# A change to a kernel

A Trainium2 kernel in raw Bass. Each change is traced through the code before it is run; then its result is given, and at the end why.

## The inputs

From the reference program:

~~~python
D_MODEL = 1024
BATCH = 1
SEQ = 256
DEPTH = 2
GLA_HEADS = 4
GLA_DK = 64
GLA_DV = 128
GLA_KEY = GLA_HEADS * GLA_DK
GLA_VAL = GLA_HEADS * GLA_DV
GATE_RANK = 16
GATE_NORMALIZER = 16.0
CHUNK = 64
CONV_CH = 512
CONV_WIDTH = 31
MIX_WIDTH = GLA_VAL + CONV_CH
IN_COLS = 2 * GLA_KEY + 2 * GLA_VAL + GATE_RANK + 2 * CONV_CH
D_FF = 2816
N_EXPERTS = 8
TOP_K = 2
N_DENSE = (DEPTH + 1) // 2
N_MOE = DEPTH // 2
EPS = 1e-6
kernel_name = "hybrid_gla_conformer_moe_trunk"
_drawn_inputs = setup_inputs
def setup_inputs(seed: int = 0) -> dict:
    key = jax.random.key(seed)
    ks = jax.random.split(key, 24)
    f32 = jnp.float32
    nrm = lambda k, s, sc: jax.random.normal(k, s, f32) * sc
    D = D_MODEL
    return {
        "x": jax.random.normal(ks[0], (BATCH, SEQ, D), f32),
        "ln1_w": 1.0 + nrm(ks[1], (DEPTH, D), 0.02),
        "w_in": nrm(ks[2], (DEPTH, D, IN_COLS), D ** -0.5),
        "w_gate_up": nrm(ks[3], (DEPTH, GATE_RANK, GLA_KEY), GATE_RANK ** -0.5),
        "b_gate": nrm(ks[4], (DEPTH, GLA_KEY), 0.1),
        "gla_norm_w": 1.0 + nrm(ks[5], (DEPTH, GLA_DV), 0.02),
        "conv_w": nrm(ks[6], (DEPTH, CONV_WIDTH, CONV_CH), CONV_WIDTH ** -0.5),
        "conv_b": nrm(ks[7], (DEPTH, CONV_CH), 0.02),
        "cn_w": 1.0 + nrm(ks[8], (DEPTH, CONV_CH), 0.02),
        "cn_b": nrm(ks[9], (DEPTH, CONV_CH), 0.02),
        "w_out": nrm(ks[10], (DEPTH, MIX_WIDTH, D), MIX_WIDTH ** -0.5),
        "ln2_w": 1.0 + nrm(ks[11], (DEPTH, D), 0.02),
        "wd_gate": nrm(ks[12], (N_DENSE, D, D_FF), D ** -0.5),
        "wd_up": nrm(ks[13], (N_DENSE, D, D_FF), D ** -0.5),
        "wd_down": nrm(ks[14], (N_DENSE, D_FF, D), D_FF ** -0.5),
        "w_router": nrm(ks[15], (N_MOE, D, N_EXPERTS), D ** -0.5),
        "we_gate": nrm(ks[16], (N_MOE, N_EXPERTS, D, D_FF), D ** -0.5),
        "we_up": nrm(ks[17], (N_MOE, N_EXPERTS, D, D_FF), D ** -0.5),
        "we_down": nrm(ks[18], (N_MOE, N_EXPERTS, D_FF, D), D_FF ** -0.5),
        "final_norm_w": 1.0 + nrm(ks[19], (D,), 0.02),
    }
def setup_inputs(seed=0):
    import zlib
    import numpy as np
    out = dict(_drawn_inputs(seed))
    spreads = {}
    factors = {}
    for name, (base, spread) in spreads.items():
        noise = np.random.default_rng([zlib.crc32(name.encode()), seed]).standard_normal(out[name].shape)
        drawn = base * np.exp(spread * noise) if base else spread * noise
        out[name] = __import__('jax').numpy.asarray(drawn.astype(out[name].dtype))
    for name, factor in factors.items():
        out[name] = (out[name] * factor).astype(out[name].dtype)
    return out
~~~

## The kernel

This version passes the check below. Parts that the changes do not touch are left out, as marked.

~~~python
from contextlib import ExitStack
import concourse.bass as bass
from concourse import mybir
F32 = mybir.dt.float32
F32R = mybir.dt.float32r
I32 = mybir.dt.int32
U8 = mybir.dt.uint8
ALU = mybir.AluOpType
ACT = mybir.ActivationFunctionType
AX = mybir.AxisListType.X
P = 128
UNIT = 2048
# ... lines 13 to 17 left out
def trunk(nc, x, ln1_w, w_in, w_gate_up, b_gate, gla_norm_w, conv_w, conv_b, cn_w, cn_b, w_out,
          ln2_w, wd_gate, wd_up, wd_down, w_router, we_gate, we_up, we_down, final_norm_w, out):
    _, T, D = x.shape
    L, _, IN_COLS = w_in.shape
    RANK, KEY = w_gate_up.shape[1:]
    DV = gla_norm_w.shape[1]
    TAPS, CH = conv_w.shape[1:]
    VAL = w_out.shape[1] - CH
    HEADS = VAL // DV
    DK = KEY // HEADS
    FF = wd_gate.shape[2]
    NE = w_router.shape[2]
    TT, KD, CT, KT = T // P, D // P, CH // P, KEY // P
    HALF = D // 2
    assert (T, D, DK, DV, KEY, L) == (256, 1024, 64, P, 256, 2) and FF % 512 == 256 and NE == 8
# ... lines 33 to 35 left out
    IN_AT = {"Q": 0, "K": KEY, "CA0": OFF_CA, "CB0": OFF_CB, "CA1": OFF_CA + 256, "CB1": OFF_CB + 256,
# ... lines 37 to 79 left out
    with ctx:
        def sem(name):
            return ctx.enter_context(nc.semaphore(name))
        def on(stack):
            return lambda name, shape, dt=F32: stack.enter_context(nc.sbuf_tensor(name, shape, dt))
# ... lines 85 to 95 left out
        t_hi, t_lo = t_both[:, 0], t_both[:, 1]
        lnw = sb("lnw", [P, D])
        ident = sb("ident", [P, P])
# ... lines 99 to 102 left out
        NPV = KT + 3 * CT + 1
        pv = sb("pv", [P, L * NPV])
# ... lines 105 to 137 left out
        o_sq = qk[:].rearrange("p a k t -> p (a k t)")
# ... lines 139 to 156 left out
        o_ss = sm("o_ss", [P, TT * HEADS])
# ... lines 158 to 171 left out
        xs_hi, y_hi = (t_hi.rearrange("p a b -> p (a b)")[:, D * k:D * (k + 1)] for k in range(2))
        xs_lo, y_lo = (t_lo.rearrange("p a b -> p (a b)")[:, D * k:D * (k + 1)] for k in range(2))
# ... lines 174 to 188 left out
        before = se("before", [P, P])
# ... lines 190 to 194 left out
        WBS = ctx.enter_context(nc.psum_tensor("WBS", [P, 4, 512], F32))
        WB = [WBS[:, i, :] for i in range(4)]
# ... lines 197 to 227 left out
        o_done, o_squared, o_summed, o_rooted, o_inverted, og_ready, o_gated, o_turned, mix_hi, mix_lo = (sem(s) for s in (
            "o_done", "o_squared", "o_summed", "o_rooted", "o_inverted", "og_ready", "o_gated", "o_turned", "mix_hi", "mix_lo"))
# ... lines 230 to 259 left out
        PV_BG, PV_CB, PV_CW, PV_CBB, PV_GN = 0, KT, KT + CT, KT + 2 * CT, KT + 3 * CT
        def param(l, at0, count, k=0):
            return slice(L * at0 + count * l + k, L * at0 + count * l + k + 1)
# ... lines 263 to 270 left out
        def in_bank(name):
            return YB[:, 2 + "QK".index(name), :] if name in "QK" else WB[IN_BANK[name]]
        def turn_bank(j, q):
            return WB[TURN_BANKS[j][q]]
# ... lines 275 to 283 left out
        def conv_operand(i):
            if i == 0:
                return shift_w[:]
            return t_mem[:, i - 1, HEADS * T:(HEADS + CT) * T].rearrange("p (q b v j) -> p q b v j", q=QS, b=4, v=2)
        def conv_bank(l, i):
            return WB[[3, 2, 3][i] if len(ON_PE[l]) == 3 else [3, 2][i]]
# ... lines 290 to 295 left out
        def _(sp):
            def small():
                sp.dma_start(tap_rows[0:2 * TAPS * L, :], conv_w[:, :, 0:2 * P].rearrange("l w (c p) -> (l w) c p", p=P)).then_inc(rows_ready, 16)
                for src, at0, k in ((b_gate, PV_BG, KT), (conv_b, PV_CB, CT), (cn_w, PV_CW, CT), (cn_b, PV_CBB, CT), (gla_norm_w, PV_GN, 1)):
# ... lines 300 to 312 left out
            def load_mixer(l):
                for j, name in enumerate(ORDER[l]):
                    c0 = IN_AT[name]
                    load(BASE[l] + j, w_in[l, :, c0:c0 + 256].rearrange("(k p) c -> p k c", p=P), 8)
# ... lines 317 to 338 left out
            def load_expert(e, item):
                for u, (what, c, part) in enumerate(plan):
# ... lines 341 to 345 left out
                    else:
                        w = wg_v if what == "gate" else wu_v
                        if u in LAST_UNITS:
                            ks = slice(4 * LAST_UNITS.index(u), 4 * LAST_UNITS.index(u) + 4)
# ... lines 350 to 370 left out
        def _(pool):
# ... lines 372 to 376 left out
            step(pool.memset(ident[:], 0.0))
            step(pool.affine_select(out=ident[:], in_=ident[:], compare_op=ALU.not_equal, fill=1.0, base=0,
# ... lines 379 to 391 left out
            for n, s in enumerate(LEVELS[1:]):
# ... lines 393 to 400 left out
                else:
                    step(pool.tensor_copy(mask_f[:, n, :], ident[:]))
# ... lines 403 to 483 left out
        def _(act):
            def hi(n, item=None):
# ... lines 486 to 495 left out
                act.activation(w_hi[:, hi_slot(n, item), :], raw[slot][:], ACT.Copy).then_inc(hi_ready, 1)
# ... lines 497 to 504 left out
            def turned(j, t):
                for g in range(2):
                    q = 2 * t + g
                    act.wait_ge(h_turned, 4 * j + q + 1)
                    act.activation(t_hi[:, 4 * g:4 * g + 4, P * t:P * (t + 1)], turn_bank(j, q).rearrange("p (k t) -> p k t", k=4),
                                   ACT.Copy).then_inc(t_hi_ready, 1)
# ... lines 511 to 518 left out
            def mixer(l):
# ... lines 520 to 526 left out
                    else:
                        act.activation(Dif, Dif, ACT.Exp, scale=1.0 / 16.0).then_inc(decay_ready, 1)
                def v_half(g):
                    if l:
                        after_unit(number_of(l, "V1"))
                        dst, src = v[:, g, :], in_bank(f"V{g}")
                    else:
                        after_unit(number_of(l, f"V{g}"))
                        dst, src = v[:, :, 256 * g:256 * (g + 1)], in_bank(f"V{g}").rearrange("p (t c) -> p t c", t=TT)
                    act.activation(dst, src, ACT.Copy).then_inc(v_ready, 1)
                def coarse(n):
                    act.wait_ge(level_done, 9 * l + n + 1)
                    if l and n == 1:
                        act.wait_ge(zeros_stored, 16 * 2 * TT)
                    s = LEVELS[n]
                    for r in range(2):
                        bank = YB[:, 2 * (n % 2) + r, :]
                        if n == 0:
                            act.activation(attx[:, r].rearrange("p a i -> p (a i)"), bank[:, 0:2 * P], ACT.Copy).then_inc(coarse_read, 1)
                            continue
                        for p0 in range(0, P, 2 * s):
                            act.activation(att[p0:p0 + s, r, :, p0 + s:p0 + 2 * s],
                                           bank.rearrange("p (a i) -> p a i", i=P)[p0:p0 + s, :, p0 // 2:p0 // 2 + s],
                                           ACT.Copy).then_inc(coarse_read, 1)
                def conv_gate(g):
                    after_unit(number_of(l, f"CB{g}"))
                    if g or l:
                        act.wait_ge(cu_ready, 2 * l + g)
                    if g == 0 and l:
                        act.wait_ge(c_silu, CT * l)
                    act.activation(cgate, in_bank(f"CB{g}").rearrange("p (c t) -> p c t", c=2),
                                   ACT.Sigmoid).then_inc(cgate_ready, 1)
                def q_k():
                    after_unit(number_of(l, "Q"))
                    act.activation(qk[:, 1].rearrange("p k t -> p (k t)"), in_bank("Q"), ACT.Copy, scale=DK ** -0.5).then_inc(qk_ready, 1)
                    after_unit(number_of(l, "K"))
                    act.activation(qk[:, 0].rearrange("p k t -> p (k t)"), in_bank("K"), ACT.Copy).then_inc(qk_ready, 1)
                    act.wait_ge(pads_ready, 3 * (l + 1) + 1)
                def gates():
                    act.wait_ge(level_done, 9 * l + 7)
                    after_unit(number_of(l, "G1"))
                    for t in range(TT):
                        act.activation(og[:, 512 * t:512 * (t + 1)], in_bank(f"G{t}"), ACT.Silu).then_inc(og_ready, 1)
                def head_squares():
                    act.wait_ge(o_done, l + 1)
                    for t in range(TT):
                        act.activation(o_sq[:, 512 * t:512 * (t + 1)], WB[t], ACT.Square).then_inc(o_squared, 1)
                def head_roots():
                    act.wait_ge(o_summed, TT * (l + 1))
                    act.activation(o_ss[:], o_ss[:], ACT.Sqrt, scale=1.0 / DV, bias=eps[:]).then_inc(o_rooted, 1)
                def head_hi():
                    act.wait_ge(o_turned, l + 1)
                    for g in range(2):
                        act.activation(t_hi[:, 2 * g:2 * g + 2, :].rearrange("p h t -> p (h t)"), WB[g], ACT.Copy,
                                       scale=pv[:, param(l, PV_GN, 1)]).then_inc(mix_hi, 1)
                def place(i):
                    act.wait_ge(conv_grouped, GROUPS_BEFORE[l] + i + 1)
                    c = ON_PE[l][i]
                    for h_ in range(2):
                        for j in range(2):
                            rows = slice(64 * h_ + 32 * j, 64 * h_ + 32 * (j + 1))
                            act.activation(acc[rows, c, :], conv_bank(l, i)[64 * j:64 * j + 32, T * h_:T * (h_ + 1)], ACT.Identity,
                                           bias=pv[rows, param(l, PV_CB, CT, c)]).then_inc(conv_placed, 1)
                if l:
                    hi(b + 4)
                    hi(b + 5)
                preload(ACT.Exp)
                if l == 0:
                    act.wait_ge(params_ready, 1)
                act.wait_ge(logit_done, l + 1)
                for k in range(KT):
                    act.activation(Difs[:, 0, k, :], YB[:, 1, T * k:T * (k + 1)], ACT.Abs,
                                   bias=pv[:, param(l, PV_BG, KT, k)]).then_inc(gate_abs, 1)
                act.wait_ge(gate_abs, KT * (l + 1))
                act.activation(Difs[:, 0], Difs[:, 0], ACT.Exp, scale=-1.0).then_inc(gate_exp, 1)
                act.wait_ge(gate_exp, l + 1)
                act.activation(Difs[:, 0], Difs[:, 0], ACT.Ln, bias=1.0).then_inc(gate_ln, 1)
                if l:
                    hi(b + 6)
                else:
                    hi(b + 3)
                    hi(b + 4)
                    hi(b + 5)
                if l == 0:
                    preload(ACT.Sigmoid)
                    conv_gate(0)
                    preload(ACT.Exp)
                    decays(0)
                    decays(1)
                    hi(b + 6)
                    hi(b + 7)
                    q_k()
                    v_half(0)
                    decays(2)
                    hi(b + 8)
                    v_half(1)
                    coarse(0)
                    hi(b + 9)
                    decays(3)
                    coarse(1)
                    hi(b + 10)
                    decays(4)
                    coarse(2)
                    hi(b + 11)
                    preload(ACT.Sigmoid)
# ... lines 632 to 690 left out
                for t in range(TT):
                    tok = slice(P * t, P * (t + 1))
                    act.wait_ge(c_varied, TT * l + t + 1)
                    act.activation(c_rms[:, tok], WB[SQUARE_BANK[t]][:, 0:P], ACT.Sqrt, scale=1.0 / CH, bias=eps[:]).then_inc(c_rooted, 1)
                preload(ACT.Silu)
                for t in range(TT):
                    act.wait_ge(c_scaled, TT * l + t + 1)
                    for c in range(CT):
                        act.activation(by_tile[t][:, c, :], acc[:, c, P * t:P * (t + 1)], ACT.Silu,
                                       scale=pv[:, param(l, PV_CW, CT, c)], bias=pv[:, param(l, PV_CBB, CT, c)]).then_inc(c_silu, 1)
                    act.wait_ge(c_silu, CT * (TT * l + t + 1))
                    act.activation(t_hi[:, HEADS:HEADS + CT, P * t:P * (t + 1)], by_tile[t], ACT.Copy).then_inc(c_hi, 1)
# ... lines 703 to 711 left out
            act.activation(w_hi[:, hi_slot(0), 0:UNIT // 2], raw[0][:, 0:UNIT // 2], ACT.Copy).then_inc(first_half_hi, 1)
            turned(0, 0)
            act.wait_ge(raw_ready[0], 16)
            act.activation(w_hi[:, hi_slot(0), UNIT // 2:], raw[0][:, UNIT // 2:], ACT.Copy).then_inc(hi_ready, 1)
            turned(0, 1)
            act.wait_ge(gr_ready, 16 * L)
            for l in range(L):
                act.activation(gr_hi[:, l], gr_raw[:, l], ACT.Copy).then_inc(small_hi, 1)
# ... lines 720 to 733 left out
            def dense_turn(c, n_free):
# ... lines 735 to 740 left out
                act.activation(dT_hi[:, c % 2].rearrange("p f t -> p (f t)"), YB[:, 0, :] if c == 0 else dact[:], ACT.Copy).then_inc(dT_hi_ready, 1)
# ... lines 742 to 765 left out
            for g in range(2):
                act.wait_ge(gathered, g + 1)
                act.activation(xs_hi[:, 4 * g:4 * g + 4, :], YB[:, 2 + g, :].rearrange("p (k j) -> p k j", k=4), ACT.Copy).then_inc(
                    [xs_half_ready, xs_hi_ready][g], 1)
            def xs_half(g, count):
                act.wait_ge(xg_turned, count)
                act.activation(xs_hi[:, 4 * g:4 * g + 4, :], WB[2 * g].rearrange("p (k j) -> p k j", k=4), ACT.Copy).then_inc(
                    [xs_half_ready, xs_hi_ready][g], 1)
            def y_part():
                act.activation(y_hi, YB[:, 0:2, :].rearrange("p a c -> p (a c)"), ACT.Copy, scale=slot_gate[:]).then_inc(y_hi_ready, 1)
            def expert(i, prev, stored=True):
                preload(ACT.Silu)
                for u in range(N_FF):
                    if u >= 2:
                        hi(MOE0 + u, i)
                    if u == 2 and prev is not None:
                        act.wait_ge(unit_used, i * N_FF + MOE0)
                        if stored:
                            if prev >= 2:
                                act.wait_ge(y_stored, 16 * (prev - 1))
                            act.activation(h[:, prev % 2, :], YB[:, 0:2, :].rearrange("p a c -> p (a c)"), ACT.Copy,
# ... lines 787 to 793 left out
                    for c in range(EC):
                        if TURN[c] + LATER_BY[c] == u:
                            act.wait_ge(eT_done, i * EC + (c + 1))
                            w = 4 if c < EC - 1 else 2
                            act.activation(eT_hi[:, 0:w, :], YB[:, 3, 0:P * w].rearrange("p (f t) -> p f t", f=w), ACT.Copy).then_inc(eT_hi_ready, 1)
                        if GATE_END[c] + LATER_BY[c] == u:
# ... lines 800 to 802 left out
                            act.activation(eg[:, 0:w], WB[c % 2][:, 0:w], ACT.Silu).then_inc(egate_ready, 1)
# ... lines 804 to 817 left out
            for half in range(2):
# ... lines 819 to 822 left out
                act.activation(y_hi[:, HALF * half:HALF * (half + 1)], YB[:, half, :], ACT.Copy, scale=slot_gate[:]).then_inc(end_hi, 1)
# ... lines 824 to 829 left out
            act.activation(h[:, 1, HALF:], h[:, 1, HALF:], ACT.Copy, scale=rstd[:, 1:2]).then_inc(normed, 1)
        @block.vector
        def _(dve):
# ... lines 833 to 839 left out
            def lo_half(n, part):
                slot, _ = slot_use(n)
                cols = slice(1024 * part, 1024 * (part + 1))
# ... lines 843 to 846 left out
            def normalize(j, t):
# ... lines 848 to 860 left out
                for half in range(2):
                    cs = slice(HALF * half, HALF * (half + 1))
                    dve.scalar_tensor_tensor(out=h[:, t, cs], in0=X[:, t, cs], scalar=rstd[:, t:t + 1], in1=weights[:, cs],
                                             op0=ALU.mult, op1=ALU.mult).then_inc([front_normed, normed][half], 1)
            def turned(j, t):
                for g in range(2):
                    q = 2 * t + g
                    dst = (slice(None), slice(4 * g, 4 * g + 4), slice(P * t, P * (t + 1)))
                    dve.wait_ge(t_hi_ready, 4 * j + q + 1)
                    dve.tensor_tensor(t_lo[dst], turn_bank(j, q).rearrange("p (k t) -> p k t", k=4), t_hi[dst].bitcast(F32),
# ... lines 871 to 904 left out
            def mixer(l):
# ... lines 906 to 911 left out
                def add_ahead(i):
                    c = ON_PE[l][i]
                    for h_ in range(2):
                        for j in range(2):
                            dve.wait_ge(conv_placed, 4 * (GROUPS_BEFORE[l] + i) + 2 * h_ + j + 1)
                            rows = slice(64 * h_ + 32 * j, 64 * h_ + 32 * (j + 1))
# ... lines 918 to 933 left out
                def conv(count):
                    for chain, c, w in DVE_CONV[l][done[0]:done[0] + count]:
                        dst = acc_odd[:] if chain != c else acc[:, c, :]
                        before_it = len([1 for a, _, k in DVE_CONV[l] if a == chain and k < w])
                        if w == 0:
                            dve.wait_ge(cu_ready, 2 * l + c // 2 + 1)
                            dve.tensor_scalar(dst, cu[:, c, 0:T], taps[:, l, 0, c:c + 1],
                                              pv[:, param(l, PV_CB, CT, c)], ALU.mult, ALU.add).then_inc(conv_step[chain], 1)
                        elif before_it == 0:
                            dve.tensor_scalar(dst, cu[:, c, w:w + T], taps[:, l, w, c:c + 1], None, ALU.mult).then_inc(conv_step[chain], 1)
                        else:
                            dve.wait_ge(conv_step[chain], STEPS_BEFORE[chain][l] + before_it)
                            dve.scalar_tensor_tensor(out=dst, in0=cu[:, c, w:w + T], scalar=taps[:, l, w, c:c + 1],
                                                     in1=dst, op0=ALU.mult, op1=ALU.add).then_inc(conv_step[chain], 1)
                    done[0] += count
                def differences(n):
                    s = LEVELS[n]
                    Dif = Difs[:, n % 2]
                    if n == 0:
                        dve.wait_ge(cum_ready, l + 1)
                    if n >= 2:
                        dve.wait_ge(qkE_ready, 8 * l + n - 1)
                    if s == P:
                        dve.tensor_tensor(Dif[:, :, 0:P], cum[:, :, P - 1:P].broadcast_to([P, KT, P]), cum[:, :, 0:P],
                                          ALU.subtract).then_inc(dif_ready, 1)
                        return
                    nb = KT * T // (2 * s)
                    blocks = cum[:].rearrange("p k (b s) -> p (k b) s", s=2 * s)
                    dst = Dif.rearrange("p k (b s) -> p (k b) s", s=2 * s)
                    ref = blocks[:, :, s - 1:s].broadcast_to([P, nb, s])
                    dve.tensor_tensor(dst[:, :, 0:s], ref, blocks[:, :, 0:s], ALU.subtract)
                    dve.tensor_tensor(dst[:, :, s:], blocks[:, :, s:], ref, ALU.subtract).then_inc(dif_ready, 1)
                def halves(a, step, s):
                    return bass.AP(a.tensor, a.offset, [list(a.ap[0]), [step + s, 2], [2 * s, KT * T // (2 * s)], [1, s]])
                def decayed(n):
                    s = LEVELS[n]
                    dve.wait_ge(decay_ready, 8 * l + n + 1)
                    if n == 0:
                        dve.wait_ge(qk_ready, 2 * (l + 1))
                    if n >= 2:
                        dve.wait_ge(level_done, 9 * l + n - 1)
                    dve.tensor_tensor(halves(qkE[n % 2], KT * T, s), halves(qk[:], KT * T, s), halves(Difs[:, n % 2], 0, s),
                                      ALU.mult).then_inc(qkE_ready, 1)
                def head_sums(t):
                    dve.wait_ge(o_squared, TT * l + t + 1)
                    dve.tensor_reduce(o_ss[:, HEADS * t:HEADS * (t + 1)], o_sq[:, 512 * t:512 * (t + 1)].rearrange("p (a c) -> p a c", c=DV),
                                      AX, ALU.add).then_inc(o_summed, 1)
                def head_gates():
                    dve.wait_ge(o_rooted, l + 1)
                    dve.reciprocal(o_ss[:], o_ss[:]).then_inc(o_inverted, 1)
                    dve.wait_ge(o_inverted, l + 1)
                    dve.wait_ge(og_ready, 2 * (l + 1))
                    for t in range(TT):
                        for hd in range(HEADS):
                            a = HEADS * t + hd
# ... lines 989 to 995 stand in the diff
                                             in0=WB[g], scalar=pv[:, param(l, PV_GN, 1)],
                                             in1=t_hi[:, 2 * g:2 * g + 2, :].rearrange("p h t -> p (h t)").bitcast(F32),
                                             op0=ALU.mult, op1=ALU.subtract).then_inc(mix_lo, 1)
                def level_read_out(n):
                    dve.wait_ge(level_done, 9 * l + n + 1)
                    if n == COARSE:
                        dve.wait_ge(coarse_read, COARSE_READS[-1] * (l + 1))
                    else:
                        dve.wait_ge(level_read, FINE * l + n - COARSE)
                    bank, s = 2 * (n % 2), LEVELS[n]
                    dst, mask = att[:].rearrange("p r a i -> p (r a) i"), masks[:, n - 1:n, :].broadcast_to([P, 4 * TT, P])
                    src = YB[:, bank:bank + 2, :].rearrange("p r (a i) -> p (r a) i", i=P)
                    if s:
                        dst, mask = (a.rearrange("p q (b w) -> p q b w", w=2 * s)[:, :, :, s:] for a in (dst, mask))
                        src = src[:, :, 0:P // 2].rearrange("p q (b w) -> p q b w", w=s)
                    dve.copy_predicated(dst, mask, src).then_inc(level_read, 1)
                if l:
                    lo(b + 4)
                if l == 0:
                    dve.wait_ge(turned_rows, 2)
                    pv_at = L * TAPS * 2
                    dve.tensor_copy(taps[:].rearrange("p l w c -> p (l w c)"), YB[:, 2, 0:pv_at])
                    ln_at = pv_at + L * NPV
                    dve.wait_ge(small_ready, 16 * 3)
                    dve.tensor_tensor(rt[:], rt_raw[:], YB[:, 2, ln_at:ln_at + KD].unsqueeze(2).broadcast_to([P, KD, NE]),
                                      ALU.mult).then_inc(router_ready, 1)
                    dve.tensor_copy(pv[:], YB[:, 2, pv_at:pv_at + L * NPV]).then_inc(params_ready, 1)
                if l == 0:
                    dve.wait_ge(router_ready, 1)
                dve.wait_ge(gr_done, l + 1)
                dve.tensor_copy(gr_t, YB[0:2 * RANK, 0, 0:T]).then_inc(gr_copied, 1)
                if l == 0:
                    dve.tensor_reduce(ident4[:], ident[:].rearrange("p (s j) -> p j s", s=4), AX, ALU.add).then_inc(ident4_ready, 1)
                lo(b + 5 if l else b + 2)
                dve.wait_ge(logit_done, l + 1)
                dve.wait_ge(gate_abs, KT * (l + 1))
                for k in range(KT):
                    ins = dve.tensor_scalar(cum[:, k, :], YB[:, 1, T * k:T * (k + 1)], pv[:, param(l, PV_BG, KT, k)], 0.0,
                                            ALU.add, ALU.min)
                ins.then_inc(gate_min, 1)
                dve.wait_ge(gate_ln, l + 1)
                dve.wait_ge(gate_min, l + 1)
                dve.tensor_tensor(cum[:], cum[:], Difs[:, 0], ALU.subtract).then_inc(gate_sub, 1)
                dve.wait_ge(gate_sub, l + 1)
                if l == 0:
                    dve.wait_ge(pool_step, 4)
                for k in range(KT):
                    for t in range(TT):
                        c = cum[:, k, P * t:P * (t + 1)]
                        ins = dve.tensor_tensor_scan(c, ones[:], c, 0.0, ALU.mult, ALU.add)
                ins.then_inc(cum_ready, 1)
                if l == 0:
                    lo(b + 3)
                differences(0)
                differences(1)
                if l == 0:
# ... lines 1052 to 1095 left out
                    head_lo(0)
                    head_lo(1)
# ... lines 1098 to 1100 left out
                else:
# ... lines 1102 to 1140 left out
                    head_lo(0)
                    head_lo(1)
# ... lines 1143 to 1147 left out
                for t in range(TT):
                    tok = slice(P * t, P * (t + 1))
                    dve.wait_ge(c_summed, TT * l + t + 1)
                    dve.scalar_tensor_tensor(out=acc[:, :, tok], in0=WB[SUM_BANK[t]][:, 0:P].unsqueeze(1).broadcast_to([P, CT, P]),
                                             scalar=-1.0 / CH, in1=acc[:, :, tok], op0=ALU.mult, op1=ALU.add).then_inc(c_centred, 1)
                lo_half(b + 12, 1)
                for t in range(TT):
                    tok = slice(P * t, P * (t + 1))
                    dve.wait_ge(c_rooted, TT * l + t + 1)
                    dve.reciprocal(c_rms[:, tok], c_rms[:, tok]).then_inc(c_inverted, 1)
                    dve.wait_ge(c_inverted, TT * l + t + 1)
                    dve.tensor_tensor(acc[:, :, tok], acc[:, :, tok], c_rms[:, tok].unsqueeze(1).broadcast_to([P, CT, P]),
                                      ALU.mult).then_inc(c_scaled, 1)
                lo_half(b + 13, 0)
                for t in range(TT):
                    tok = slice(P * t, P * (t + 1))
                    dve.wait_ge(c_hi, TT * l + t + 1)
                    dve.tensor_tensor(t_lo[:, HEADS:HEADS + CT, tok], c_sq.rearrange("p (c t) -> p c t", c=CT)[:, :, tok],
                                      t_hi[:, HEADS:HEADS + CT, tok].bitcast(F32), ALU.subtract).then_inc(c_lo, 1)
# ... lines 1167 to 1175 left out
            for half, made, ready in ((0, first_half_hi, first_half_lo), (1, hi_ready, lo_ready)):
                if half:
                    turned(0, 0)
                part = slice(UNIT // 2 * half, UNIT // 2 * (half + 1))
# ... lines 1180 to 1196 left out
            def dense_act(c, n):
# ... lines 1198 to 1205 left out
                up = WB[0] if c == CHUNKS - 1 else dact[:]
# ... lines 1207 to 1271 left out
            def normalize_half(half):
                cs = slice(HALF * half, HALF * (half + 1))
# ... lines 1274 to 1351 left out
            def xs_part(count):
                for g, ready in enumerate((xs_half_ready, xs_hi_ready)):
                    half = slice(4 * g, 4 * g + 4)
                    dve.wait_ge(ready, count)
                    dve.tensor_tensor(xs_lo[:, half, :], WB[2 * g].rearrange("p (k j) -> p k j", k=4),
# ... lines 1357 to 1363 left out
            for g, ready in enumerate((xs_half_ready, xs_hi_ready)):
                half = slice(4 * g, 4 * g + 4)
# ... lines 1366 to 1369 left out
            dve.tensor_copy(picked[:], WB[1][:, 0:3]).then_inc(picked_ready, 1)
            dve.tensor_copy(mark_r[:, :, 0], mark[:, :, 0])
            dve.wait_ge(counts_done, 1)
            step(dve.tensor_scalar(over[:, 0, :], WB[2][:, 0:NE], float(P), None, ALU.is_gt))
            dve.memset(started[:, 0:1], 0.0).then_inc(eact_ready, 1)
            dve.memset(started[:, 1:2], 0.0).then_inc(quad_added, 1)
            def sum_rows(piece):
                t, rank, half = piece // 4, piece // 2 % 2, piece % 2
                cs = slice(HALF * half, HALF * (half + 1))
# ... lines 1379 to 1408 left out
            def expert(i, prev, stored=True):
                for u in range(N_FF):
# ... lines 1411 to 1421 left out
                    for c in range(EC):
# ... lines 1423 to 1427 left out
                        if UP_END[c] + LATER_BY[c] == u:
# ... lines 1429 to 1431 left out
                            up = WB[2 + c % 2][:, 0:w] if c < EC - 1 else WB[c % 2][:, w:2 * w]
# ... lines 1433 to 1456 left out
            for half in range(2):
                cols = slice(HALF * half, HALF * (half + 1))
# ... lines 1459 to 1461 left out
            for n, r in enumerate((0, 1, 2, 3)):
# ... lines 1463 to 1465 left out
                dve.tensor_tensor(dst, dst, WB[r], ALU.add).then_inc(quad_added, 1)
# ... lines 1467 to 1475 left out
        def _(pe):
# ... lines 1477 to 1484 left out
            def channels_unit(n, bank, between=None):
                hi, lo = (w.rearrange("p (k c) -> p k c", k=KD) for w in unit(n))
                for f in range(2):
# ... lines 1488 to 1490 left out
                    for k in range(KD):
                        cols = slice(P * f, P * (f + 1))
                        pe.matmul(dst, lo[:, k, cols], t_hi[:, k, :], start=(k == 0), stop=False)
                        pe.matmul(dst, hi[:, k, cols], t_hi[:, k, :], start=False, stop=False)
                        ins = pe.matmul(dst, hi[:, k, cols], t_lo[:, k, :], start=False, stop=(k == KD - 1))
                ins.then_inc(unit_used, 1)
            def dense_unit(n, banks):
# ... lines 1498 to 1501 left out
                for f in range(2):
                    for k in range(KD):
                        ins = pe.matmul(banks[:, f, 0:T], lo[:, k, P * f:P * (f + 1)], t_hi[:, k, :], start=False, stop=(k == KD - 1))
                ins.then_inc(unit_used, 1)
            def narrow(dst, both, j):
                for k in range(KD):
# ... lines 1508 to 1510 left out
                    pe.matmul(dst, small, t_hi[:, k, :], start=(k == 0), stop=False)
                    ins = pe.matmul(dst, small, t_lo[:, k, :], start=False, stop=(k == KD - 1))
                return ins
            def tokens_half(n, bank, t, j=None, within=None):
# ... lines 1515 to 1519 left out
                for k in range(KD):
# ... lines 1521 to 1525 left out
                    tok = slice(P * t, P * (t + 1))
# ... lines 1527 to 1530 left out
                    pe.matmul(dst, t_hi[:, k, tok], hi[:, k, :], start=(k == 0), stop=False)
                    pe.matmul(dst, t_hi[:, k, tok], lo[:, k, :], start=False, stop=False)
                    ins = pe.matmul(dst, t_lo[:, k, tok], hi[:, k, :], start=False, stop=(k == KD - 1))
                if t == TT - 1:
                    ins.then_inc(unit_used, 1)
            def tokens_pair(n, bank, t, j=None, within=None):
# ... lines 1537 to 1542 left out
                for k in range(KD):
                    tok = slice(P * t, P * (t + 1))
# ... lines 1545 to 1548 left out
                    pe.matmul(dst, t_hi[:, k, tok], hi[:, :, k, :], start=(k == 0), stop=False)
                    pe.matmul(dst, t_hi[:, k, tok], lo[:, :, k, :], start=False, stop=False)
                    ins = pe.matmul(dst, t_lo[:, k, tok], hi[:, :, k, :], start=False, stop=(k == KD - 1))
# ... lines 1552 to 1556 left out
            def down_half(n, a_hi, a_lo, k0, t, first=False, last=False, between=None):
                hi, lo = (w.rearrange("p (k c) -> p k c", k=2) for w in unit(n))
                tok = slice(P * t, P * (t + 1))
                for k in range(2):
                    if k and between is not None:
                        between()
                    for a, w, s, e in ((a_hi, hi, True, False), (a_hi, lo, False, False), (a_lo, hi, False, True)):
                        for half in range(2):
                            ins = pe.matmul(YB[:, 2 * t + half, :], a[:, k0 + k, tok], w[:, k, HALF * half:HALF * (half + 1)],
# ... lines 1566 to 1570 left out
            def down_unit(n, a_hi, a_lo, k0, first, between=None, late=None):
                hi, lo = (w.rearrange("p (k c) -> p k c", k=2) for w in unit(n))
                for k in range(2):
                    for t in range(TT):
                        tok = slice(P * t, P * (t + 1))
# ... lines 1576 to 1579 left out
                        for a, w, s in ((a_hi, hi, True), (a_hi, lo, False), (a_lo, hi, False)):
                            for half in range(2):
                                ins = pe.matmul(YB[:, 2 * t + half, :], a[:, k0 + k, tok], w[:, k, HALF * half:HALF * (half + 1)],
# ... lines 1583 to 1613 left out
            def turn_x(t, halves):
                for g in halves:
# ... lines 1616 to 1619 left out
                    for k in range(4):
                        c0 = P * (4 * g + k)
                        ins = pe.transpose(turn_bank(3, 2 * t + g)[:, P * k:P * (k + 1)], X[:, t, c0:c0 + P], ident[:])
# ... lines 1623 to 1633 left out
            def turn_h(j, t):
                for g in range(2):
# ... lines 1636 to 1639 left out
                    for k in range(4):
                        ins = pe.transpose(turn_bank(j, q)[:, P * k:P * (k + 1)], h[:, t, P * (4 * g + k):P * (4 * g + k + 1)], ident[:])
# ... lines 1642 to 1645 left out
            def mixer(l):
                b = BASE[l]
                def gate_logits():
                    pe.wait_ge(gr_copied, l + 1)
                    for k in range(KT):
                        ins = pe.matmul(YB[:, 1, T * k:T * (k + 1)], wgu[:, l, P * k:P * (k + 1)], gr_t, start=True, stop=True)
                    ins.then_inc(logit_done, 1)
                def channels(name, **more):
                    channels_unit(number_of(l, name), in_bank(name), **more)
                def tokens(name):
                    tokens_unit(number_of(l, name), in_bank(name))
                def tokens_tile(name, t, j=None, within=None):
                    tokens_half(number_of(l, name), in_bank(name), t, j, within)
                done = [0]
                def conv(count):
                    for i, c, h_, q in PE_CONV[l][done[0]:done[0] + count]:
                        if done[0] == 0:
                            pe.wait_ge(v_ready, 2 * (l + 1))
                        if done[0] % (2 * QS) == 0:
                            if c == 1:
                                pe.wait_ge(shifted_ready[0], 16 * 16 * (FIRST_BEFORE[l] + 1))
                            else:
                                pe.wait_ge(shifted_ready[1], 16 * 16 * (l + 1))
                            pe.wait_ge(shift_w_ready, GROUPS_BEFORE[l] + i + 1)
                            if i == 2:
                                pe.wait_ge(conv_placed, 4 * (GROUPS_BEFORE[l] + 1))
                                pe.wait_ge(conv_added, 4 * (GROUPS_BEFORE[l] + 1))
                        for j in range(2):
                            ins = pe.matmul(conv_bank(l, i)[64 * j:64 * (j + 1), T * h_:T * (h_ + 1)],
                                            conv_operand(i)[:, q, 2 * h_ + j].rearrange("p v j -> p (v j)"),
                                            shifted[:, 4 * (c - 1) + 2 * h_ + j, 4 * q:4 * q + T],
                                            start=(q == 0), stop=(q == QS - 1))
                        done[0] += 1
                        if done[0] % (2 * QS) == 0:
                            ins.then_inc(conv_grouped, 1)
                def gates_tile(t):
                    if t:
                        pe.wait_ge(cu_ready, 2 * (l + 1))
                    else:
                        pe.wait_ge(v_ready, 2 * l + 1)
                    tokens_pair(number_of(l, "G0"), in_bank(f"G{t}"), t)
                def heads():
                    pe.wait_ge(coarse_read, COARSE_READS[-1] * (l + 1))
                    pe.wait_ge(level_read, FINE * (l + 1))
                    pe.wait_ge(og_ready, 2 * (l + 1))
                    pe.wait_ge(v_ready, 2 * (l + 1))
                    for hd in range(HEADS):
                        hp, r = divmod(hd, 2)
                        vs = slice(DV * hd, DV * (hd + 1))
                        pe.matmul(WB[0][:, vs], att[:, r, hp, :], v[:, 0, vs], start=True, stop=True)
                        pe.matmul(WB[1][:, vs], attx[:, r, hp, :], v[:, 0, vs], start=True, stop=False)
# ... lines 1697 to 1705 stand in the diff
                    ins.then_inc(o_turned, 1)
                def level(n):
                    if n == 0:
                        pe.wait_ge(qk_ready, 2 * (l + 1))
                    if n < 8:
                        pe.wait_ge(qkE_ready, 8 * l + n + 1)
                        src = qkE[n % 2]
                    else:
                        src = qk
                    if 2 <= n < COARSE + 2:
                        pe.wait_ge(coarse_read, COARSE_READS[-1] * l + COARSE_READS[n - 2])
                    elif n >= 2:
                        pe.wait_ge(level_read, FINE * l + n - 1 - COARSE)
                    if n == 0:
                        pairs = [(hp, hp, slice(0, P), slice(P, T)) for hp in range(2)]
                    else:
                        pairs = [(2 * t + hp, hp, slice(P * t, P * (t + 1)), slice(P * t, P * (t + 1))) for t in range(TT) for hp in range(2)]
                    for place, hp, js, is_ in pairs:
                        for r in range(2):
                            rows = slice(DK * r, DK * (r + 1))
                            bank = YB[:, 2 * (n % 2) + r, :]
                            queries, width = src[rows, 1, hp, is_], P
                            if 1 <= n < 8:
                                queries, width = queries.rearrange("p (b w) -> p b w", w=2 * LEVELS[n])[:, :, LEVELS[n]:], P // 2
                            ins = pe.matmul(bank[:, P * place:P * place + width], src[rows, 0, hp, js], queries, start=True, stop=True)
                    ins.then_inc(level_done, 1)
                if l == 0:
                    def unread_ones(count):
                        for _ in range(count):
                            pe.matmul(YB[:, 0, 0:P], ident[:], ones[:], start=True, stop=True)
                    unread_ones(2)
                    pe.wait_ge(first_lnw_ready, 16)
                    pe.transpose(YB[:, 1, 0:KD], lnw[0:KD, 0:P], ident[0:KD, 0:KD]).then_inc(first_lnw_turned, 1)
                    unread_ones(1)
                    pe.wait_ge(first_lnw_columns, 1)
                    for k in range(KD):
                        ins = pe.transpose(YB[:, 2 + k // 4, P * (k % 4):P * (k % 4 + 1)], lnw[:, P + k:P + k + 1].broadcast_to([P, P]), ident[:])
                    ins.then_inc(first_lnw_spread, 1)
                    unread_ones(3)
                    turn_h(0, 0)
                    unread_ones(4)
                    turn_h(0, 1)
                    unread_ones(3)
                if l:
                    tokens_pair(number_of(l, "V0"), in_bank("V0"), 0, 2, within=lambda: turn_h(2, 1))
                else:
                    tokens_tile("V0", 0, 0)
                if l == 0:
                    pe.wait_ge(small_hi, L)
                    pe.wait_ge(small_lo, L)
                narrow(YB[0:2 * RANK, 0, 0:T], gr_both[:, l], 2 * l).then_inc(gr_done, 1)
                if l == 0:
# ... lines 1758 to 1792 left out
                pe.wait_ge(mix_hi, 2 * (l + 1))
                pe.wait_ge(mix_lo, 2 * (l + 1))
                def channel_sums(g):
                    pe.wait_ge(acc_summed, 2 * l + g + 1)
                    for t in range(TT):
                        ins = pe.matmul(WB[SUM_BANK[t]][:, 0:P], ones[:], acc_sum[:, g, P * t:P * (t + 1)], start=(g == 0), stop=(g == 1))
                        if g:
                            ins.then_inc(c_summed, 1)
                down_unit(b + N_IN, t_hi, t_lo, 0, True, between=lambda: channel_sums(0), late=lambda: channel_sums(1))
                for t in range(TT):
                    pe.wait_ge(c_squared, TT * l + t + 1)
                    for c in range(CT):
                        ins = pe.matmul(WB[SQUARE_BANK[t]][:, 0:P], ones[:], c_sq[:, T * c + P * t:T * c + P * (t + 1)],
                                        start=(c == 0), stop=(c == CT - 1))
                    ins.then_inc(c_varied, 1)
                down_unit(b + N_IN + 1, t_hi, t_lo, 2, False)
                last_two(2 * l + 1, b + N_IN + 2, [(t_hi, t_lo, HEADS), (t_hi, t_lo, HEADS + 2)])
            def turn_params():
                pe.wait_ge(rows_ready, 16 * 7)
                at0 = 0
                for rows, n in ((tap_rows[:], L * TAPS * 2), (pv_rows[:], L * NPV + KD)):
                    pe.transpose(YB[:, 2, at0:at0 + n], rows[0:n, :], ident[0:n, 0:n]).then_inc(turned_rows, 1)
                    at0 += n
            def turn_shift_rows():
                pe.wait_ge(shift_rows_ready, 16 * L * QS * 2)
                n = 24 * QS
                for l in range(L):
                    ins = pe.transpose(YB[:, 3, n * l:n * (l + 1)], shift_rows[0:n, l, :], ident[0:n, 0:n])
# ... lines 1821 to 1824 left out
            tokens_pair(n, WB[0], 0, 1, within=lambda: turn_h(1, 1))
            tokens_pair(n, WB[1], 1, 1)
            n += 2
            for c in range(1, CHUNKS):
# ... lines 1829 to 1831 left out
                if c == 1:
                    pe.wait_ge(added, TT)
                    pe.wait_ge(dact_ready, 1)
                    for f in range(2):
                        for t in range(TT):
                            ins = pe.transpose(YB[:, 0, T * f + P * t:T * f + P * (t + 1)],
                                               dact[:, 256 * t + P * f:256 * t + P * (f + 1)], ident[:])
# ... lines 1839 to 1845 left out
                else:
                    channels_unit(n + 1, WB[0])
# ... lines 1848 to 1855 left out
            def unread(count):
                hi, _ = unit(MOE0, 0)
                for _ in range(count):
                    pe.matmul(WB[0], hi[:, 0:P], hi[:, 0:512], start=True, stop=True)
# ... lines 1860 to 1871 left out
            pe.matmul(WB[2][:, 0:NE], ones[:], ch[:, 0, :], start=True, stop=False)
            pe.matmul(WB[2][:, 0:NE], ones[:], ch[:, 1, :], start=False, stop=True).then_inc(counts_done, 1)
            unread(3)
            def gather(g, bank):
                for k in range(4):
                    cs = slice(P * (4 * g + k), P * (4 * g + k + 1))
# ... lines 1878 to 1880 left out
            def scatter(r, bank):
                t, half = divmod(r, 2)
                cs = slice(HALF * half, HALF * (half + 1))
                tok = slice(P * t, P * (t + 1))
                pe.matmul(bank, selT[:, tok], y_hi[:, cs], start=True, stop=False)
                pe.matmul(bank, selT[:, tok], y_lo[:, cs], start=False, stop=True).then_inc(scattered, 1)
# ... lines 1887 to 1897 left out
            for t in range(TT):
                ins = pe.matmul(WB[1][:, 0:3], sel[:, t, :].bitcast(F32), mark[:, t, :], start=(t == 0), stop=(t == TT - 1))
            ins.then_inc(selT_done, 1)
            def expert(i, prev, stored=True):
                for u, (what, c, part) in enumerate(plan):
# ... lines 1903 to 1906 left out
                    if what != "down":
                        k0 = 4 * (LAST_UNITS.index(u) if u in LAST_UNITS else part)
                        hi, lo = (w.rearrange("p (k c) -> p k c", k=4) for w in (hi, lo))
                        bank = WB[(0 if what == "gate" or u in LAST_UNITS else 2) + c % 2]
# ... lines 1911 to 1944 left out
                    if u in TURN:
                        tc = TURN.index(u)
                        pe.wait_ge(eact_ready, i * EC + (tc + 2))
                        for f in range(4 if tc < EC - 1 else 2):
                            ins = pe.transpose(YB[:, 3, P * f:P * (f + 1)], eact[:, P * f:P * (f + 1)], ident[:])
# ... lines 1950 to 1956 left out
                    if u == LAST_UNITS[0]:
                        pe.wait_ge(xg_ready, i * 16 + 16)
                        for g in range(2):
                            for k in range(4):
                                ins = pe.transpose(WB[2 * g][:, P * k:P * (k + 1)], xg[:, P * (4 * g + k):P * (4 * g + k + 1)], ident[:])
# ... lines 1962 to 1970 left out
            for half in range(2):
                pe.wait_ge(end_hi, half + 1)
                pe.wait_ge(end_lo, half + 1)
                for t in range(TT):
                    scatter(2 * t + half, WB[2 * t + half])
# ... lines 1976 to 1991 left out
~~~

## The check

Each version is built for the chip and then run in the instruction-level simulator with its race detector on. The run must end, and the outputs must be finite and agree with the reference within bounds. A version can fail by a data race, a semaphore race, a deadlock, NaN or inf, wrong values, a read of memory that it has not written, or a refusal by the build. The simulator fills memory that was never written with NaN and refuses most reads of bytes that still belong to an earlier tile.

## Change 1, to the kernel above

~~~diff
--- before.py
+++ after.py
@@ -989,7 +989,7 @@
                             gate = og.rearrange("p (t g c) -> p g t c", g=2, t=TT)[:, hd // 2, t, DV * (hd % 2):DV * (hd % 2 + 1)]
                             ins = dve.scalar_tensor_tensor(out=o_sq[:, DV * a:DV * (a + 1)], in0=WB[t][:, DV * hd:DV * (hd + 1)],
                                                            scalar=o_ss[:, a:a + 1], in1=gate, op0=ALU.mult, op1=ALU.mult)
-                    ins.then_inc(o_gated, 1)
+                        ins.then_inc(o_gated, 1)
                 def head_lo(g):
                     dve.wait_ge(mix_hi, 2 * l + g + 1)
                     dve.scalar_tensor_tensor(out=t_lo[:, 2 * g:2 * g + 2, :].rearrange("p h t -> p (h t)"),
@@ -1697,9 +1697,9 @@
                         ins = pe.matmul(WB[1][:, vs], att[:, r, 2 + hp, :], v[:, 1, vs], start=False, stop=True)
                     ins.then_inc(o_done, 1)
                 def turn_heads():
-                    pe.wait_ge(o_gated, l + 1)
-                    for hd in range(HEADS):
-                        for t in range(TT):
+                    for t in range(TT):
+                        pe.wait_ge(o_gated, TT * l + t + 1)
+                        for hd in range(HEADS):
                             a = HEADS * t + hd
                             c0 = T * (hd % 2) + P * t
                             ins = pe.transpose(WB[hd // 2][:, c0:c0 + P], o_sq[:, DV * a:DV * (a + 1)], ident[:])
~~~

### Trace

1. The hunks.
 - Hunk 1, `head_gates` on the Vector engine: `ins.then_inc(o_gated, 1)` moves from the indent of `for t` to the indent of `for hd`, so it sits inside the `t` loop. It touches `o_gated`, `o_sq` and `WB[t]`.
 - Hunk 2, `turn_heads` on the Tensor engine: the loops swap to `t` outside and `hd` inside. The wait becomes `pe.wait_ge(o_gated, TT * l + t + 1)`, once per `t`. It touches `o_sq`, `ident` and the destination `WB[hd // 2]`.

2. Counts of `o_gated`. TT = 256 / 128 = 2 and HEADS = 4. For each `t` the inner loop ends with `ins` bound to the op of hd = 3, and that op carries one increment. Layer 0 gives 1 (after t = 0) and 2 (after t = 1); layer 1 gives 3 and 4. The waits are 2*0+0+1 = 1, then 2; in layer 1 they are 3, then 4. Every wait has a matching increment from a single engine. Whether an unprinted line also uses `o_gated` cannot be seen. No hang or semaphore race arises from the printed counts.

3. Does a wait of 1 cover all of tile 0's `o_sq`? The transposes for t = 0 read `o_sq[:, DV*a : DV*(a+1)]` with a = 0..3, columns 0 to 511. The gating ops for t = 0 write the same a = 0..3. The increment is on the fourth op. The Trainium skill's PSUM page calls the Vector engine's queue strict FIFO, so the fourth completion stands after the first three. The source operand is covered.

4. The last increment. `ins.then_inc(o_turned, 1)` stays after both loops, and `ins` is now the transpose t = 1, hd = 3, in either order the last issued. Matmuls complete in program order, so `head_hi`, which waits `o_turned, l + 1`, still sees all eight transposes. That part holds.

5. What is in the destination banks when the first transposes run? `heads` writes tile 0's outputs into `WB[0][:, vs]` and tile 1's outputs into `WB[1][:, vs]`, with `vs` covering columns 0 to 511 over the four heads. `head_gates` reads `in0=WB[t][:, DV * hd:DV * (hd + 1)]`. So the t = 1 gating reads all of `WB[1]`: hd = 0 reads columns 0:128, hd = 1 reads 128:256, hd = 2 reads 256:384, hd = 3 reads 384:512.

6. Where do the t = 0 transposes write? The bank is `WB[hd // 2]` and c0 = 256 * (hd % 2) + 128 * t.
 - hd = 0: WB[0] columns 0:128.
 - hd = 1: WB[0] columns 256:384.
 - hd = 2: WB[1] columns 0:128.
 - hd = 3: WB[1] columns 256:384.
 The destination bank is selected by head pair, while the source bank is selected by token tile. Bank 0 is free by then, as its four readers on the Vector engine finished before increment 1. Bank 1 is not.

7. Is anything ordering the hd = 2 transpose behind the t = 1 gating reads? The only wait ahead of it is `pe.wait_ge(o_gated, 1)` in layer 0. That is met when op t = 0, hd = 3 completes. The next Vector op, t = 1, hd = 0, reads WB[1] columns 0:128 and has no increment; only t = 1, hd = 3 raises the count to 2, and the Tensor engine waits for that only before its t = 1 transposes. In the old code the single wait came after all eight gating reads, so both banks were free. Now the write of WB[1] 0:128 is unordered with the read by t = 1, hd = 0, and the write of 256:384 is unordered with the read by t = 1, hd = 2.

8. Is it real in time as well? Tensor engine needs two short transposes before the WB[1] ones, while the Vector engine runs four PSUM-sourced 128-column ops on WB[1]. They overlap in the same bank and all four quadrants. The Trainium skill's PSUM page states that a Tensor write and a Vector read in one bank and quadrant at once raises a collision, whichever columns they use. Beyond the collision, the hd = 2 read may receive transposed data in place of o.

9. Other users of those banks. `head_squares` reads `WB[t]` on the Scalar engine, but gating follows `o_rooted`, which follows `o_summed` and `o_squared`, so those reads are finished. The t = 1 transposes wait for the count of 2, after all reads. Layer 1 repeats step 7 with counts 3 and 4.

10. Weighing. The counts balance and the source reads are covered, but the t = 0 transposes for heads 2 and 3 write `WB[1]` while the t = 1 gating still reads it, and no semaphore stands between. This missing order exists on every schedule and would be met in layer 0, before any output comparison. Wrong values would be only its consequence. The forecast is a data race on PSUM bank `WB[1]`.

Verdict before the run: it fails with a data race (chance of passing: 2 in 100).

### Result

The version failed with a data race.

~~~text
PsumBankConflict: PSUM bank conflict (core 0): PE WRITE(WBS) and the earlier DVE READ(WBS) both use PSUM bank 5, partitions 0-31, and nothing orders them: the earlier instruction is DVE instruction #119 and engine PE is only synchronized with DVE instructions through #115.
Prior Instruction I-3468 : DVE TensorScalarPtr out=[dt.float32@qk_set+896:[[1024, 128], [1, 128]]] in=[dt.float32@WBS_set+896:[[2048, 128], [1, 128]], dt.float32@o_ss_set+7:[[8, 128], [1, 1]], dt.float32@qkE_set+896:[[1024, 128], [1, 128]]] op0=AluOpType.mult reverse0=False op1=AluOpType.mult reverse1=False apply_transpose=False is_tensor_scalar_addr=False is_scalar_tensor_tensor=True is_tensor_tensor_scan=False negate_second_output=False  update:S[o_gated]++1
Current Instruction I-6049 :  PE Matmult out=[dt.float32@WBS_set+512:[[2048, 128], [1, 128]]] in=[dt.float32@ident_set:[[128, 128], [1, 128]], dt.float32@qk_set+256:[[1024, 128], [1, 128]]] start_tensor_calc=True stop_tensor_calc=True is_transpose=True tile_size=(128, 128) tile_position=(0, 0) 
~~~

## Trying a fix

Steps 6 and 7 found it. `WBS_set+512` with source `qk_set+256` is t = 0, hd = 2; Vector #119, increment included, is t = 1, hd = 3, and #115 the last op covered. Heads 2 and 3 need both tiles' reads finished; heads 0 and 1 need only tile 0's.

~~~diff
--- before.py
+++ after.py
@@ -1701,4 +1701,6 @@
                         pe.wait_ge(o_gated, TT * l + t + 1)
                         for hd in range(HEADS):
+                            if hd == 2:
+                                pe.wait_ge(o_gated, TT * (l + 1))
                             a = HEADS * t + hd
                             c0 = T * (hd % 2) + P * t
~~~

The wait for 2, in layer 1 for 4, orders every write of `WB[1]` after all its gating reads. Before it only `WB[0]` is written, whose readers precede the first increment. The Vector engine reaches that count without needing anything that the Tensor engine issues after this wait, so no cycle arises. The repeated wait in tile 1 is already met. The remaining risk is a left-out use of `o_gated` that still expects one increment per layer. Chance of passing: 94 in 100.

The patched version passed the check.

The pass confirms that with the second wait no bank conflict is left and the values agree; the patched version was not run on a chip. It cures the fault without surplus order: `WB[1]` is written only after all its gating reads. Heads 0 and 1 of tile 0 may still be turned while tile 1 is gated, but heads 2 and 3 give up that overlap. The forecast's doubt about left-out uses of `o_gated` was not borne out.

## Why change 1 failed

The deciding rule comes from the Trainium skill's PSUM page: two engines' accesses to one bank and quadrant need an order between them, whichever columns they use. Before the change, the single wait `pe.wait_ge(o_gated, l + 1)` was met only after all eight gating ops, so both banks were free.

A chip would be exposed too: the page reports a hardware error and wrong read data when such accesses overlap. Whether they overlap in a given run was not tested.

The trace in hindsight. The forecast was right. Step 6 decided it by setting the t = 0 destinations beside the t = 1 sources; step 7 found that no wait separates them. Step 7 pairs accesses by equal columns, while the message pairs a write with a read of other columns, which step 8's bank rule covers. Step 8's "They overlap" in time was a guess: the message shows only the missing order. Step 2 left open whether unseen lines use `o_gated`; the patched version keeps the new counts and passes, so no such line broke the check. No second fault showed.

To carry over. When one wait is split into a wait per tile, list for each early write which PSUM bank and 32-partition quadrants it lands in, and check that every other engine's access to that bank in those quadrants is ordered before or after the write, whichever columns it uses.
